# FFN down-projection seven-product steps: weight sums shared between Pool-queue accumulating DMAs and VectorE, with a new choice of steps and reordered copies

A Trainium2 kernel in raw Bass, reviewed for correctness before it was run.

## The reference

~~~python
import jax, jax.numpy as jnp
from jax import lax
import numpy as np
D_MODEL = 1024
BATCH = 1
SEQ = 256
DEPTH = 2
HEAD_DIM = 64
GROUP_HEADS = 4
GROUP_WIDTH = GROUP_HEADS * HEAD_DIM
N_GROUPS = 4
MIX_WIDTH = N_GROUPS * GROUP_WIDTH
ROPE_THETA = 10000.0
EPS = 1e-6
Q_BLOCK = 128
NEG = -1e30
MLA_Q_RANK = 192
MLA_KV_RANK = 128
MLA_NOPE = 64
MLA_ROPE = 32
MLA_V = 64
MLA_QK = MLA_NOPE + MLA_ROPE
SWA_KV_HEADS = 2
WINDOW = 128
MOBA_BLOCK = 256
MOBA_TOPK = 3
D_FF = 2816
CONV_WIDTH = 3
PLE_DIM = 256
SB_COLS = 3 * GROUP_WIDTH
MLA_COLS = MLA_Q_RANK + MLA_KV_RANK + MLA_ROPE
SWA_COLS = GROUP_WIDTH + 2 * SWA_KV_HEADS * HEAD_DIM
MOBA_COLS = 3 * GROUP_WIDTH
OFF_SB = 0
OFF_MLA = OFF_SB + SB_COLS
OFF_SWA = OFF_MLA + MLA_COLS
OFF_MOBA = OFF_SWA + SWA_COLS
N_IN = OFF_MOBA + MOBA_COLS
kernel_name = 'hybrid_parallel_head_groups_block'
def rms_norm(x, g):
    xf = x.astype(jnp.float32)
    y = xf * lax.rsqrt(jnp.mean(xf * xf, axis=-1, keepdims=True) + EPS)
    return (y * g.astype(jnp.float32)).astype(x.dtype)
def rope(x, pos):
    half = x.shape[-1] // 2
    inv = ROPE_THETA ** (-jnp.arange(half, dtype=jnp.float32) / half)
    ang = pos.astype(jnp.float32)[..., None] * inv
    cos = jnp.cos(ang)[:, :, None, :]
    sin = jnp.sin(ang)[:, :, None, :]
    xf = x.astype(jnp.float32)
    x1, x2 = xf[..., :half], xf[..., half:]
    return jnp.concatenate([x1 * cos - x2 * sin, x2 * cos + x1 * sin], axis=-1).astype(x.dtype)
def map_query_blocks(fn, q):
    B, S, H, d = q.shape
    nq = S // Q_BLOCK
    qb = q.reshape(B, nq, Q_BLOCK, H, d).transpose(1, 0, 2, 3, 4)
    out = lax.map(fn, (qb, jnp.arange(nq)))
    return out.transpose(1, 0, 2, 3, 4).reshape(B, S, H, out.shape[-1])
def stick_breaking_attn(q, k, v):
    S = q.shape[1]
    scale = q.shape[-1] ** -0.5
    kpos = jnp.arange(S)
    def block(args):
        qb, i = args
        qpos = i * Q_BLOCK + jnp.arange(Q_BLOCK)
        z = jnp.einsum('bqhd,bshd->bhqs', qb, k, preferred_element_type=jnp.float32) * scale
        mask = kpos[None, :] < qpos[:, None]
        log_beta = jax.nn.log_sigmoid(z)
        log_keep = jnp.where(mask, jax.nn.log_sigmoid(-z), 0.0)
        shifted = jnp.concatenate([log_keep[..., 1:], jnp.zeros_like(log_keep[..., :1])], axis=-1)
        tail = lax.cumsum(shifted, axis=3, reverse=True)
        w = jnp.where(mask, jnp.exp(log_beta + tail), 0.0).astype(v.dtype)
        return jnp.einsum('bhqs,bshd->bqhd', w, v)
    return map_query_blocks(block, q)
def causal_softmax_attn(q, k, v):
    S = q.shape[1]
    scale = q.shape[-1] ** -0.5
    kpos = jnp.arange(S)
    def block(args):
        qb, i = args
        qpos = i * Q_BLOCK + jnp.arange(Q_BLOCK)
        s = jnp.einsum('bqhd,bshd->bhqs', qb, k, preferred_element_type=jnp.float32) * scale
        s = jnp.where(kpos[None, :] <= qpos[:, None], s, NEG)
        pr = jax.nn.softmax(s, axis=-1).astype(v.dtype)
        return jnp.einsum('bhqs,bshd->bqhd', pr, v)
    return map_query_blocks(block, q)
def sliding_window_sink_attn(q, k, v, sinks):
    B, S, Hq, d = q.shape
    Hkv = k.shape[2]
    G = Hq // Hkv
    nb = S // WINDOW
    scale = d ** -0.5
    qb = q.reshape(B, nb, WINDOW, Hkv, G, d)
    kb = k.reshape(B, nb, WINDOW, Hkv, d)
    vb = v.reshape(B, nb, WINDOW, Hkv, d)
    pad = ((0, 0), (1, 0), (0, 0), (0, 0), (0, 0))
    kcat = jnp.concatenate([jnp.pad(kb, pad)[:, :-1], kb], axis=2)
    vcat = jnp.concatenate([jnp.pad(vb, pad)[:, :-1], vb], axis=2)
    s = jnp.einsum('bnqkgd,bnskd->bnkgqs', qb, kcat, preferred_element_type=jnp.float32) * scale
    qi = jnp.arange(WINDOW)[:, None] + WINDOW
    si = jnp.arange(2 * WINDOW)[None, :]
    band = (si <= qi) & (qi - si < WINDOW)
    has_prev = (jnp.arange(nb)[:, None, None] > 0) | (si[None] >= WINDOW)
    mask = band[None] & has_prev
    s = jnp.where(mask[None, :, None, None], s, NEG)
    sink = sinks.astype(jnp.float32).reshape(Hkv, G)[None, None, :, :, None, None]
    sink = jnp.broadcast_to(sink, s.shape[:-1] + (1,))
    pr = jax.nn.softmax(jnp.concatenate([s, sink], axis=-1), axis=-1)[..., :-1].astype(v.dtype)
    o = jnp.einsum('bnkgqs,bnskd->bnqkgd', pr, vcat)
    return o.reshape(B, S, Hq, d)
def moba_attn(q, k, v):
    B, S, H, d = q.shape
    nblk = -(-S // MOBA_BLOCK)
    s_pad = nblk * MOBA_BLOCK
    padw = ((0, 0), (0, s_pad - S), (0, 0), (0, 0))
    kblk = jnp.pad(k, padw).reshape(B, nblk, MOBA_BLOCK, H, d).transpose(0, 3, 1, 2, 4)
    vblk = jnp.pad(v, padw).reshape(B, nblk, MOBA_BLOCK, H, d).transpose(0, 3, 1, 2, 4)
    kmean = jnp.mean(kblk.astype(jnp.float32), axis=3)
    top = min(MOBA_TOPK, nblk)
    scale = d ** -0.5
    b_idx = jnp.arange(B)[:, None, None, None]
    h_idx = jnp.arange(H)[None, :, None, None]
    blk_ids = jnp.arange(nblk)
    def block(args):
        qb, i = args
        qh = qb.transpose(0, 2, 1, 3)
        own = (i * Q_BLOCK) // MOBA_BLOCK
        qpos = i * Q_BLOCK + jnp.arange(Q_BLOCK)
        gate = jnp.einsum('bhqd,bhnd->bhqn', qh.astype(jnp.float32), kmean)
        gate = jnp.where(blk_ids < own, gate, NEG)
        _, top_idx = lax.top_k(gate, top)
        valid = jnp.arange(top) < own
        ksel = kblk[b_idx, h_idx, top_idx]
        vsel = vblk[b_idx, h_idx, top_idx]
        s_sel = jnp.einsum('bhqd,bhqjsd->bhqjs', qh, ksel, preferred_element_type=jnp.float32) * scale
        s_sel = jnp.where(valid[:, None], s_sel, NEG)
        k_own = lax.dynamic_index_in_dim(kblk, own, axis=2, keepdims=False)
        v_own = lax.dynamic_index_in_dim(vblk, own, axis=2, keepdims=False)
        s_own = jnp.einsum('bhqd,bhsd->bhqs', qh, k_own, preferred_element_type=jnp.float32) * scale
        own_pos = own * MOBA_BLOCK + jnp.arange(MOBA_BLOCK)
        s_own = jnp.where(own_pos[None, :] <= qpos[:, None], s_own, NEG)
        n_sel = top * MOBA_BLOCK
        logits = jnp.concatenate([s_sel.reshape(B, H, Q_BLOCK, n_sel), s_own], axis=-1)
        pr = jax.nn.softmax(logits, axis=-1).astype(v.dtype)
        p_sel = pr[..., :n_sel].reshape(B, H, Q_BLOCK, top, MOBA_BLOCK)
        o = (jnp.einsum('bhqjs,bhqjsd->bhqd', p_sel, vsel)
             + jnp.einsum('bhqs,bhsd->bhqd', pr[..., n_sel:], v_own))
        return o.transpose(0, 2, 1, 3)
    return map_query_blocks(block, q)
def causal_depthwise_conv(u, w, b):
    C = u.shape[-1]
    y = lax.conv_general_dilated(u, w[:, None, :].astype(u.dtype), window_strides=(1,),
                                 padding=[(CONV_WIDTH - 1, 0)],
                                 dimension_numbers=('NWC', 'WIO', 'NWC'),
                                 feature_group_count=C)
    return y + b.astype(u.dtype)
def setup_inputs(seed: int = 0) -> dict:
    key = jax.random.key(seed)
    ks = jax.random.split(key, 32)
    f32 = jnp.float32
    def nrm(k, shape, fan_in):
        return jax.random.normal(k, shape, f32) * (fan_in ** -0.5)
    def gain(k, shape):
        return 1.0 + 0.05 * jax.random.normal(k, shape, f32)
    L = DEPTH
    return {
        'x': jax.random.normal(ks[0], (BATCH, SEQ, D_MODEL), f32),
        'p': jax.random.normal(ks[1], (DEPTH, BATCH, SEQ, PLE_DIM), f32),
        'positions': jnp.tile(jnp.arange(SEQ, dtype=jnp.int32)[None, :], (BATCH, 1)),
        'attn_norm': gain(ks[2], (L, D_MODEL)),
        'w_in': nrm(ks[3], (L, D_MODEL, N_IN), D_MODEL),
        'mla_q_norm': gain(ks[4], (L, MLA_Q_RANK)),
        'mla_w_uq': nrm(ks[5], (L, MLA_Q_RANK, GROUP_HEADS * MLA_QK), MLA_Q_RANK),
        'mla_kv_norm': gain(ks[6], (L, MLA_KV_RANK)),
        'mla_w_ukv': nrm(ks[7], (L, MLA_KV_RANK, GROUP_HEADS * (MLA_NOPE + MLA_V)), MLA_KV_RANK),
        'mla_q_gain': gain(ks[8], (L, MLA_QK)),
        'mla_k_gain': gain(ks[9], (L, MLA_QK)),
        'swa_q_gain': gain(ks[10], (L, HEAD_DIM)),
        'swa_k_gain': gain(ks[11], (L, HEAD_DIM)),
        'swa_sinks': 0.5 * jax.random.normal(ks[12], (L, GROUP_HEADS), f32),
        'moba_q_gain': gain(ks[13], (L, HEAD_DIM)),
        'moba_k_gain': gain(ks[14], (L, HEAD_DIM)),
        'group_norm': gain(ks[15], (L, MIX_WIDTH)),
        'w_o': nrm(ks[16], (L, MIX_WIDTH, D_MODEL), MIX_WIDTH * 2 * DEPTH),
        'ffn_norm': gain(ks[17], (L, D_MODEL)),
        'w_up': nrm(ks[18], (L, D_MODEL, 2 * D_FF), D_MODEL),
        'conv_w': nrm(ks[19], (L, CONV_WIDTH, 2 * D_FF), CONV_WIDTH),
        'conv_b': 0.01 * jax.random.normal(ks[20], (L, 2 * D_FF), f32),
        'w_down': nrm(ks[21], (L, D_FF, D_MODEL), D_FF * 2 * DEPTH),
        'ple_proj': nrm(ks[22], (L, PLE_DIM, D_MODEL), PLE_DIM * 2 * DEPTH),
        'ple_gate': nrm(ks[23], (L, D_MODEL, D_MODEL), D_MODEL),
    }
def reference(x, p, positions, attn_norm, w_in, mla_q_norm, mla_w_uq, mla_kv_norm, mla_w_ukv,
              mla_q_gain, mla_k_gain, swa_q_gain, swa_k_gain, swa_sinks, moba_q_gain, moba_k_gain,
              group_norm, w_o, ffn_norm, w_up, conv_w, conv_b, w_down, ple_proj, ple_gate):
    B, S, _ = x.shape
    H = GROUP_HEADS
    for i in range(DEPTH):
        h = rms_norm(x, attn_norm[i])
        proj = h @ w_in[i]
        sb = proj[..., OFF_SB:OFF_SB + SB_COLS].reshape(B, S, 3, H, HEAD_DIM)
        o_a = stick_breaking_attn(sb[:, :, 0], sb[:, :, 1], sb[:, :, 2])
        mla = proj[..., OFF_MLA:OFF_MLA + MLA_COLS]
        c_q = rms_norm(mla[..., :MLA_Q_RANK], mla_q_norm[i])
        c_kv = rms_norm(mla[..., MLA_Q_RANK:MLA_Q_RANK + MLA_KV_RANK], mla_kv_norm[i])
        k_pe = mla[..., MLA_Q_RANK + MLA_KV_RANK:]
        q_m = (c_q @ mla_w_uq[i]).reshape(B, S, H, MLA_QK)
        kv_m = (c_kv @ mla_w_ukv[i]).reshape(B, S, H, MLA_NOPE + MLA_V)
        k_m = jnp.concatenate([kv_m[..., :MLA_NOPE],
                               jnp.broadcast_to(k_pe[:, :, None, :], (B, S, H, MLA_ROPE))], axis=-1)
        v_m = kv_m[..., MLA_NOPE:]
        q_m = rms_norm(q_m, mla_q_gain[i])
        k_m = rms_norm(k_m, mla_k_gain[i])
        q_m = jnp.concatenate([q_m[..., :MLA_NOPE], rope(q_m[..., MLA_NOPE:], positions)], axis=-1)
        k_m = jnp.concatenate([k_m[..., :MLA_NOPE], rope(k_m[..., MLA_NOPE:], positions)], axis=-1)
        o_b = causal_softmax_attn(q_m, k_m, v_m)
        swa = proj[..., OFF_SWA:OFF_SWA + SWA_COLS]
        kvw = SWA_KV_HEADS * HEAD_DIM
        q_c = swa[..., :GROUP_WIDTH].reshape(B, S, H, HEAD_DIM)
        k_c = swa[..., GROUP_WIDTH:GROUP_WIDTH + kvw].reshape(B, S, SWA_KV_HEADS, HEAD_DIM)
        v_c = swa[..., GROUP_WIDTH + kvw:].reshape(B, S, SWA_KV_HEADS, HEAD_DIM)
        q_c = rope(rms_norm(q_c, swa_q_gain[i]), positions)
        k_c = rope(rms_norm(k_c, swa_k_gain[i]), positions)
        o_c = sliding_window_sink_attn(q_c, k_c, v_c, swa_sinks[i])
        mb = proj[..., OFF_MOBA:OFF_MOBA + MOBA_COLS].reshape(B, S, 3, H, HEAD_DIM)
        q_d = rope(rms_norm(mb[:, :, 0], moba_q_gain[i]), positions)
        k_d = rope(rms_norm(mb[:, :, 1], moba_k_gain[i]), positions)
        o_d = moba_attn(q_d, k_d, mb[:, :, 2])
        groups = jnp.stack([o_a.reshape(B, S, GROUP_WIDTH), o_b.reshape(B, S, GROUP_WIDTH),
                            o_c.reshape(B, S, GROUP_WIDTH), o_d.reshape(B, S, GROUP_WIDTH)], axis=2)
        groups = rms_norm(groups, group_norm[i].reshape(N_GROUPS, GROUP_WIDTH))
        x = x + groups.reshape(B, S, MIX_WIDTH) @ w_o[i]
        h = rms_norm(x, ffn_norm[i])
        u = causal_depthwise_conv(h @ w_up[i], conv_w[i], conv_b[i])
        x = x + (jax.nn.silu(u[..., :D_FF]) * u[..., D_FF:]) @ w_down[i]
        x = x + (p[i] @ ple_proj[i]) * jax.nn.sigmoid(x @ ple_gate[i])
    return x
_drawn_inputs = setup_inputs
def setup_inputs(seed=0):
    import zlib
    import numpy as np
    out = dict(_drawn_inputs(seed))
    spreads = {}
    factors = {'mla_q_norm': 4.667,
     'mla_q_gain': 4.278,
     'mla_k_gain': 4.526,
     'swa_q_gain': 4.066,
     'swa_k_gain': 4.485,
     'swa_sinks': 64.0,
     'moba_q_gain': 4.8,
     'moba_k_gain': 4.567,
     'conv_b': 8.0}
    for name, (base, spread) in spreads.items():
        noise = np.random.default_rng([zlib.crc32(name.encode()), seed]).standard_normal(out[name].shape)
        drawn = base * np.exp(spread * noise) if base else spread * noise
        out[name] = __import__('jax').numpy.asarray(drawn.astype(out[name].dtype))
    for name, factor in factors.items():
        out[name] = (out[name] * factor).astype(out[name].dtype)
    return out
~~~

## The kernel before

This version passed the check below.

Parts that the change does not touch are left out, as marked.

~~~python
from contextlib import ExitStack
import numpy as np
import concourse.bass as bass
from concourse import mybir
F32 = mybir.dt.float32
F32R = mybir.dt.float32r
BF16 = mybir.dt.bfloat16
I32 = mybir.dt.int32
ALU = mybir.AluOpType
ACT = mybir.ActivationFunctionType
AX = mybir.AxisListType
P = 128
D = 1024
SEQ = 256
DEPTH = 2
TT = SEQ // P
KT = D // P
H = 4
HD = 64
GW = H * HD
ROPE_THETA = 10000.0
EPS = 1e-6
NEG = -1e30
QR, KVR = 192, 128
NOPE, PE_DIM = 64, 32
QK = NOPE + PE_DIM
DFF = 2816
FT = DFF // P
PLE = 256
OFF_SB, OFF_MLA = 0, 3 * GW
OFF_SWA = OFF_MLA + QR + KVR + PE_DIM
OFF_MOBA = OFF_SWA + GW + 2 * 2 * HD
MLA_COLS = QR + KVR + PE_DIM
LAT_TWICE = 384
SB, MLA, SWA, MOBA = range(4)
G_FFN, G_GROUP = 0, D
S_SWAQ, S_SWAK, S_MOBAQ, S_MOBAK = 0, 64, 128, 192
S_MLAQ, S_MLAK = 256, 256 + QK
S_QN = S_MLAK + QK
S_KVN = S_QN + QR
S_SINK = S_KVN + KVR
S_ALL = S_SINK + H
S_ROW = -(-S_ALL // 16) * 16
RING = 3
DEEP = 6
(M_MLA_A, M_MLA_B, M_SB_Q, M_SB_K, M_SB_V, M_MOBA_A, M_MOBA_B, M_SWA_A, M_SWA_B, M_MOBA_V
 ) = range(10)
WIN_PARTS = [(OFF_MLA, MLA_COLS, 0, KT // 2), (OFF_MLA, MLA_COLS, KT // 2, KT // 2),
             (OFF_SB, 256, 0, KT), (OFF_SB + 256, 256, 0, KT), (OFF_SB + 512, 256, 0, KT),
             (OFF_MOBA, 512, 0, KT // 2), (OFF_MOBA, 512, KT // 2, KT // 2),
             (OFF_SWA, 512, 0, KT // 2), (OFF_SWA, 512, KT // 2, KT // 2),
             (OFF_MOBA + 512, 256, 0, KT)]
SWA_BANKS = (7, 2)
WO_ROWS = [(0, 2), (2, 2), (6, 1), (7, 1), (4, 2)]
GATE_ROWS = [(0, 2), (2, 2), (4, 2), (6, 1), (7, 1)]
U_WO = len(WIN_PARTS)
U_PROJ = U_WO + len(WO_ROWS)
U_FFN = U_PROJ + 1
U_POOL = U_FFN + 2
STEPS = FT // 2
SEVEN = (3, 5, 7, 9)
FEW = len(SEVEN)
DVE_FROM = 3
def eights(s):
    return s - sum(f < s for f in SEVEN)
def unit_up(s, half):
    return U_FFN + 2 * s + half
WHOLE = (M_MLA_A, M_MLA_B, U_PROJ)
HIGHS, LOWS = [0], [0]
for _u in range(U_POOL):
    HIGHS.append(HIGHS[-1] + (_u not in WHOLE and _u != M_SWA_B))
    LOWS.append(LOWS[-1] + (_u not in WHOLE and _u != U_WO))
U_DOWN = U_FFN + 2 * STEPS
U_GATE = U_DOWN + STEPS
UNITS = U_GATE + len(GATE_ROWS)
EARLY = 2
assert UNITS % DEEP == 0
MAGIC = 1.5 * 2.0 ** 23
TWO_PI = [6.28125, 0.0019353071693331003, 1.0253691153482577e-11]
SLOT = 2048
UP_AT = 32
COLS = ([n * w for _, w, _, n in WIN_PARTS] + [n * D for _, n in WO_ROWS]
        + [SLOT] * (U_GATE - U_PROJ) + [n * D for _, n in GATE_ROWS])
assert len(COLS) == UNITS and max(COLS) == SLOT
_at = [0]
def _cols(n):
    _at[0] += n
    return _at[0] - n
ST_X = _cols(8)
ST_L = _cols(8)
ST_PE = _cols(2)
ST_M = _cols(32)
ST_B = _cols(32)
ST_S = _cols(24)
RS_MLA, RS_MOBA, RS_SWA = _cols(8), _cols(8), _cols(8)
MX = _cols(8)
NB = _cols(8)
SNK = _cols(8)
DENS = [_cols(8) for _ in range(3)]
RDEN = _cols(8)
ST_G = _cols(16)
ST_ALL = _at[0]
GROUP_ORDER = [SB, MLA, MOBA, SWA]
PER_LAYER = {
    "x_squared": 8, "roots": 15, "mean_ready": 2, "up_first": 1, "hn_ready": 4, "xT_ready": 12, "hT_ready": 4, "roots_wide": 1, "row_root": 1,
    "xT_high": 12, "xT_low": 12, "pr_ready": 6, "squared": 7, "sums_ready": 4, "ssk_ready": 1,
    "lat_done": 2, "lat_T": 2, "cT_ready": 2, "mla_up": 2, "mla_up_ready": 4, "v_ready": 6,
    "mla_qk": 2, "mla_T": 2, "mT_ready": 4, "rrow_ready": 1, "up_high": 2, "up_low": 2, "cT_low": 2, "proj_high": 2, "proj_low": 2, "mla_high": 1, "mla_low": 1, "mla_a_high": 1, "mla_a_low": 1, "sbq_high": 1, "sbq_low": 1, "moba_qk": 1,
    "moba_T": 2, "mobaT_ready": 6, "swa_qk": 1, "swa_T": 2, "swaT_ready": 6, "sbT_ready": 3,
    "scores_ready": 9, "upper_rows": 3, "softmax_bias": 9, "sink_arg": 3,
    "sink_exp": 1, "probs_ready": 24, "probs_T": 9, "pt_ready": 7, "pv_ready": 4, "o_copied": 4, "o_T": 4, "pt_last": 2,
    "out_low": 1, "group_out": 3, "group_sq": 8, "group_done": 4, "sb_z": 3, "sb_abs": 3, "sb_exp": 3,
    "sb_log": 3, "sb_soft": 3, "sp_high": 3, "sp_low": 3, "sb_minus": 3, "sb_probs": 3, "groups_T": 4, "mix_ready": 4, "mix_low": 4,
    "wo_done": 3, "x_mid": 4, "low_copied": 2 * STEPS, "halves_summed": 2 * STEPS, "tap2": 4 * STEPS, "tap1": 4 * STEPS, "conv_done": 4 * STEPS,
    "silu": STEPS, "prod": STEPS, "g_high": STEPS - FEW, "g_low": STEPS - FEW,
    "w_sums": 4 * FEW, "a_sums": FEW, "a_rounded": FEW, "a_rest": FEW, "w_rounded": FEW, "w_rest": FEW,
    "down_low": STEPS - DVE_FROM, "sevens_done": 1, "sevens_copied": 2,
    "proj_done": 3, "pp_ready": 4, "down_done": 3, "x_mlp": 4, "gate_ready": 3, "sigmoid": 4, "ple_term": 4,
    "x_done": 4, "tables": 1, "sg_landed": 16, "uq_landed": 16, "uq2_landed": 32,
    "ukv_landed": 16, "conv_landed": 16, "p_landed": 16, "ng_landed": 16,
}
PAIRED = (0, 2, 1, 3)
GROUPED = (0, 1, 2, 3)
EVEN_ODD = ((slice(0, HD), slice(0, H, 2)), (slice(HD, P), slice(1, H, 2)))
LOW_HIGH = ((slice(0, HD), slice(0, 2)), (slice(HD, P), slice(2, H)))
PART_BANKS = (5, 4, 6)
PART_COLS = (slice(512, 1024), slice(0, 512), slice(1024, 1536))
PARTS = 3
AT_START, AT_MIDDLE, AT_GATE = (4, 5, 6, 7), (0, 1, 2, 3), (4, 5, 6, 7)
PROJ_BANKS = (4, 6, 5, 7)
def part_heads(order, part):
    if part == 1:
        return slice(0, H)
    heads = order[part:part + 2]
    return slice(H + heads[0], H + heads[1] + 1, heads[1] - heads[0])
def build(nc, x_in, p_cols, positions, w_in, w_uq, w_ukv, attn_cols, norm_gains,
          small_gains, w_o, w_up, conv_cols, w_down, ple_proj, ple_gate, out):
    with ExitStack() as ctx:
        def sb(name, shape, dt=F32):
            return ctx.enter_context(nc.sbuf_tensor(name, shape, dt))
        def sem(name):
            return ctx.enter_context(nc.semaphore(name))
        with nc.sbuf_tensor("raw", [P, DEEP, SLOT], F32) as raw:
            pass
        wl = sb("wl", [P, DEEP, SLOT], F32R)
        wh0 = sb("wh0", [P, SLOT + UP_AT], F32R)
        rope_c = sb("rope_c", [P, TT, HD])
# ... lines 148 to 160 left out
        with nc.sbuf_tensor("proj_h", [P, SLOT], F32R) as proj_h:
            pass
        hT = sb("hT", [P, KT, SEQ])
        with nc.sbuf_tensor("quarters", [P, 2, 1536], F32) as quarters:
# ... lines 165 to 170 left out
        with nc.sbuf_tensor("g_plain", [P, 2 * STEPS, 512], F32) as g_plain:
# ... lines 172 to 174 left out
        with nc.sbuf_tensor("g_late", [P, 2, STEPS - EARLY, 2, SEQ], F32R) as g_late:
# ... lines 176 to 178 left out
        with nc.sbuf_tensor("mT_r", [P, 2 * H * SEQ], F32R) as mT_r:
# ... lines 180 to 187 left out
        with nc.sbuf_tensor("pT_l", [P, 2, SEQ], F32R) as pT_l:
# ... lines 189 to 191 left out
        with nc.sbuf_tensor("a_high", [P, 2, 7 * P], F32R) as a_high:
            pass
        ng = sb("ng", [P, 2 * D])
        with nc.sbuf_tensor("uq_l", [P, 2, H * QK], F32R) as uq_l:
            pass
        uq = sb("uq", [P, 2, H * QK])
        with nc.sbuf_tensor("ukv_l", [P, H * 2 * HD], F32R) as ukv_l:
# ... lines 199 to 205 left out
        with nc.sbuf_tensor("pb_r", [P, 1536], F32R) as pb_r:
            pass
        pb = sb("pb", [P, 1536])
        with nc.sbuf_tensor("pt_r", [P, 1536], F32R) as pt_r:
# ... lines 210 to 223 left out
        ps = ctx.enter_context(nc.psum_tensor("ps", [P, 8, 512], F32))
# ... lines 225 to 275 left out
        F = {name: sem(name) for name in PER_LAYER}
# ... lines 277 to 291 left out
        def per_head(ap, width):
            return ap.unsqueeze(2).broadcast_to([P, ap.shape[1], width])
        def unit_done(eng, layer, u):
            eng.wait_ge(w_used, layer * UNITS + u + 1 + RING)
        def highs(layer, u):
            n = len(WHOLE) + 1
# ... lines 298 to 304 left out
        def _(sp):
            for t in range(TT):
                sp.dma_start(x[:, t, :], x_in[0, t * P:(t + 1) * P, :]).then_inc(x_landed[t], 16)
            for layer in range(DEPTH):
                base = before(layer)
                def load(src, u):
                    slot, k = u % DEEP, src.shape[1]
                    if layer or u >= DEEP:
                        sp.wait_ge(w_used, layer * UNITS + u - DEEP + 1 + RING)
                    sp.dma_start(raw[:, slot, 0:COLS[u]].rearrange("p (k n) -> p k n", k=k),
                                 src).then_inc(raw_landed[slot], 16)
                def rows(w, k, n):
                    return w[layer][k * P:(k + n) * P, :].rearrange("(k p) n -> p k n", p=P)
# ... lines 318 to 343 left out
        def _(pool):
# ... lines 345 to 370 left out
            for layer in range(DEPTH):
                base = before(layer)
                def low(u, done=ffn_l_made):
                    slot, n = u % DEEP, COLS[u]
                    pool.wait_ge(h_made, highs(layer, u))
                    pool.tensor_tensor(wl[:, slot, 0:n], raw[:, slot, 0:n],
                                       w_high(u)[:, 0:n].bitcast(F32), ALU.subtract
                                       ).then_inc(done, 1)
# ... lines 379 to 417 left out
                def make_tables():
                    for i, c in enumerate((S_SWAQ, S_SWAK, S_MOBAQ, S_MOBAK)):
                        def gain(a, n):
                            return sg[:, a:a + n].unsqueeze(1).broadcast_to([P, TT, n])
# ... lines 422 to 435 left out
                pool.wait_ge(F["sums_ready"], base["sums_ready"] + 2)
                ssk = stat(ST_M + 8, 8).rearrange("p (t h) -> p t h", t=TT)
                chained(pool.tensor_tensor(ssk, ssk, stat(ST_PE, 2).unsqueeze(2)
                                           .broadcast_to([P, TT, H]), ALU.add))
                chained(mean(ST_M, 16, QK))
                pool.tensor_tensor(stat(ST_M + 24, 8), stat(ST_M + 8, 8), neg_half[:, 0:8],
                                   ALU.pow).then_inc(F["roots"], 1)
                chained(pool.tensor_tensor(stat(ST_M + 16, 8), stat(ST_M, 8), neg_half[:, 0:8],
                                           ALU.pow))
                query_scale(RS_MLA, stat(ST_M + 16, 8).rearrange("p (t h) -> p t h", t=TT), QK)
                heads_root(ST_B, H, RS_MOBA, 3)
                low(U_WO, F["out_low"])
                heads_root(ST_S, 2, RS_SWA, 4, group=0)
                for n in range(1, 4):
                    group_root(n)
                for t in range(TT):
                    x_root(1, t)
                pool.wait_ge(F["hn_ready"], base["hn_ready"] + 4)
                for u in (*range(U_POOL, U_DOWN + DVE_FROM), *range(U_GATE, UNITS)):
                    low(u)
                if layer + 1 < DEPTH:
                    pool.wait_ge(F["sg_landed"], 16 * (layer + 2))
                    make_tables()
        @block.scalar
        def _(act):
            act.dma_start(gcol[:], attn_cols).then_inc(gcol_landed, 16)
            def x_square(i):
                t, c = quarter(i)
                return act.activation(hn[:, t, c], x[:, t, c], ACT.Square, scale=D ** -0.5,
                                      accum_out=stat(ST_X + i))
            for layer in range(DEPTH):
                base = before(layer)
                def high(u, halves=None):
                    slot, n, c = u % DEEP, COLS[u], 0
                    act.wait_ge(raw_landed[slot],
                                (layer * (UNITS // DEEP) + u // DEEP + 1) * 16)
                    last = u - RING
                    while last in WHOLE:
                        last -= RING
                    act.wait_ge(w_used, layer * UNITS + last + 1 + RING)
                    if halves:
                        c = n // 2
                        act.activation(w_high(u)[:, 0:c], raw[:, slot, 0:c], ACT.Copy
                                       ).then_inc(F[halves], 1)
                    act.activation(w_high(u)[:, c:n], raw[:, slot, c:n], ACT.Copy
                                   ).then_inc(h_made, 1)
                def x_high(n, banks, quarters=range(4)):
                    for k in quarters:
                        t, half = divmod(k, 2)
                        c = slice(4 * half, 4 * half + 4), slice(t * P, (t + 1) * P)
# ... lines 486 to 493 left out
                def latent_high(a, unit, layer, name):
                    n = COLS[unit]
                    act.wait_ge(raw_landed[unit], (layer * (UNITS // DEEP) + 1) * 16)
                    act.activation(a[:, 0:n], raw[:, unit, 0:n], ACT.Copy).then_inc(F[name], 1)
                def copied(dst, src, ready, n, done, **kw):
                    if ready == "unit":
                        unit_done(act, layer, n)
                    else:
                        act.wait_ge(F[ready], base[ready] + n)
                    act.activation(dst, src, ACT.Copy, **kw).then_inc(F[done], 1)
                def rooted(dst, src, t, name, n, done):
                    if name == "unit":
                        unit_done(act, layer, n)
                    else:
                        act.wait_ge(F[name], base[name] + n)
                    act.activation(dst, src, ACT.Identity, scale=stat(ST_X + 6 + t)
                                   ).then_inc(F[done], 1)
                def exps(g, rs, den, order=PAIRED, parts=range(PARTS)):
# ... lines 512 to 515 left out
                    for part in parts:
# ... lines 517 to 519 left out
                        w = (w.stop - w.start) // len(cols)
                        for i, col in enumerate(cols):
                            c = PART_COLS[part].start + i * w
                            act.activation(pb[:, c:c + w],
# ... lines 524 to 685 left out
                act.activation(pT_h[:], pT[:], ACT.Copy).then_inc(F["proj_high"], 1)
                act.wait_ge(raw_landed[U_PROJ % DEEP],
                            (layer * (UNITS // DEEP) + U_PROJ // DEEP + 1) * 16)
                act.activation(proj_h[:], raw[:, U_PROJ % DEEP, :], ACT.Copy
                               ).then_inc(F["proj_high"], 1)
                high(13)
# ... lines 692 to 714 left out
                def low_half(s, half):
                    bank = 4 * (1 - s % 2) + 2 * half
                    unit_done(act, layer, unit_up(s, half))
                    act.activation(low_halves[half], ps[:, bank:bank + 2, SEQ:2 * SEQ], ACT.Copy
                                   ).then_inc(F["low_copied"], 1)
# ... lines 720 to 729 left out
                    act.wait_ge(F["conv_done"], base["conv_done"] + s * 4 + 2)
                    act.activation(g, g, ACT.Silu).then_inc(F["silu"], 1)
                def product_high(s):
                    act.wait_ge(F["prod"], base["prod"] + s + 1)
                    act.activation(g_high(s), cv[s % 2][:, 0:2, :], ACT.Copy
                                   ).then_inc(F["g_high"], 1)
                def seven_high(i):
                    u = U_DOWN + SEVEN[i]
                    if i > 1:
                        unit_done(act, layer, U_DOWN + SEVEN[i - 2])
                    act.wait_ge(F["a_sums"], base["a_sums"] + i + 1)
                    act.activation(a_high[:, i % 2, 0:3 * P], g_flat(SEVEN[i], True)[:, P:4 * P],
                                   ACT.Copy)
                    act.activation(a_high[:, i % 2, 3 * P:7 * P], g_flat(SEVEN[i], False), ACT.Copy
                                   ).then_inc(F["a_rounded"], 1)
                    if i == 1:
                        act.wait_ge(F["prod"], base["prod"] + STEPS - 1)
                        act.wait_ge(F["g_low"], base["g_low"] + eights(STEPS - 1))
                    act.wait_ge(F["w_sums"], base["w_sums"] + 4 * i + 4)
                    act.activation(quarter_highs(i), quarters[:, i % 2], ACT.Copy
                                   ).then_inc(F["w_rounded"], 1)
                act.wait_ge(F["conv_landed"], base["conv_landed"] + 16)
                high(U_FFN + 2)
                for s in range(STEPS):
                    low_half(s, 0)
                    high(unit_up(s, 0) + 3)
                    if s and s - 1 not in SEVEN:
                        product_high(s - 1)
                    if s > 1 and s - 2 in SEVEN:
                        act.wait_ge(F["prod"], base["prod"] + s - 1)
                    elif s > 1:
                        act.wait_ge(F["g_low"], base["g_low"] + eights(s - 1))
                    taps(s, 0)
                    low_half(s, 1)
                    high(unit_up(s, 1) + 3)
                    silu(s)
                    taps(s, 1)
                product_high(STEPS - 1)
                for s in range(DVE_FROM, STEPS):
                    if s in SEVEN:
                        act.wait_ge(F["w_sums"], base["w_sums"] + 4 * SEVEN.index(s) + 2)
                    high(U_DOWN + s)
                    if s in SEVEN:
                        seven_high(SEVEN.index(s))
                high(U_GATE)
                act.wait_ge(F["sevens_done"], base["sevens_done"] + 1)
                for o, bank in ((both_sums, 6), (minus_both, 5)):
                    act.activation(o, ps[:, bank, :], ACT.Copy).then_inc(F["sevens_copied"], 1)
                high(U_GATE + 1)
                x_high(8, AT_GATE)
                for n in range(2, len(GATE_ROWS)):
                    high(U_GATE + n)
                if layer + 1 < DEPTH:
                    act.wait_ge(F["g_low"], base["g_low"] + STEPS - FEW)
                    latent_high(pt_r, M_MLA_B, layer + 1, "mla_high")
                    latent_high(pb_r, M_MLA_A, layer + 1, "mla_a_high")
                for b in range(4):
                    t, c = quarter(b)
                    if b < 3:
                        act.wait_ge(F["gate_ready"], base["gate_ready"] + b + 1)
                    else:
                        unit_done(act, layer, UNITS - 1)
                    act.activation(hn[:, t, c], ps[:, b, :], ACT.Sigmoid
                                   ).then_inc(F["sigmoid"], 1)
                    if layer + 1 < DEPTH and b:
                        act.wait_ge(F["x_done"], base["x_done"] + b)
                        x_square(b - 1).then_inc(F["x_squared"], 1)
        @block.tensor
        def _(pe):
# ... lines 799 to 804 left out
            for layer in range(DEPTH):
                base = before(layer)
                def unit(u):
                    if u in WHOLE:
                        pe.wait_ge(raw_landed[u % DEEP],
                                   (layer * (UNITS // DEEP) + u // DEEP + 1) * 16)
                    elif u == U_WO:
                        pe.wait_ge(F["out_low"], layer + 1)
                    elif u < U_POOL:
                        pe.wait_ge(l_made, lows(layer, u))
                    elif U_DOWN + DVE_FROM <= u < U_GATE:
                        pe.wait_ge(F["down_low"],
                                   base["down_low"] + u + 1 - U_DOWN - DVE_FROM)
                    else:
                        pe.wait_ge(ffn_l_made, ffn_lows(layer, u))
                    return u % DEEP, w_high(u)
                def split_product(dst, a_h, a_l, b_h, b_l, start, stop):
                    pe.matmul(dst, a_h, b_h, start=start, stop=False, skip_group_check=True)
                    pe.matmul(dst, a_h, b_l, start=False, stop=False, skip_group_check=True)
                    return pe.matmul(dst, a_l, b_h, start=False, stop=stop,
                                     skip_group_check=True)
                def project_tile(u, t, banks, col, quarters=None, part=None):
                    (slot, high), (_, w, k0, n) = unit(u), WIN_PARTS[u]
                    if quarters is not None:
                        pe.wait_ge(F["hT_ready"], base["hT_ready"] + 2 * t + quarters + 1)
                    for i in part or range(n):
                        k, c, tok = k0 + i, slice(i * w, (i + 1) * w), slice(t * P, (t + 1) * P)
                        o = ps[:, banks[t], col:col + w]
                        if u in WHOLE:
                            mm = pe.matmul(o, hT[:, k, tok], raw[:, slot, c], start=k == 0,
                                           stop=k == KT - 1, skip_group_check=True)
                        else:
                            mm = split_product(o, hT_h[:, k, tok], hT_l[:, k, tok],
                                               high[:, c], wl[:, slot, c], k == 0,
                                               k == KT - 1)
                    if t == TT - 1 and i == n - 1:
                        mm.then_inc(w_used, 1)
                def project(u, banks, col):
                    for t in range(TT):
                        project_tile(u, t, banks, col)
                def project_T(u, bank, columns=range(2), blocks=range(KT), halves=False):
                    slot, high = (u % DEEP, w_high(u)) if halves else unit(u)
                    for j in columns:
                        for k in blocks:
                            c = slice(k * 256 + j * P, k * 256 + (j + 1) * P)
                            mm = split_product(ps[:, bank, j * 256:(j + 1) * 256],
                                               high[:, c], wl[:, slot, c], hT_h[:, k, :],
                                               hT_l[:, k, :], j == 0 and k == 0, k == KT - 1)
                    if j == 1 and k == KT - 1:
                        mm.then_inc(w_used, 1)
                def x_T(src, banks, ready, quarters=range(4)):
                    for k in quarters:
                        t, half = divmod(k, 2)
                        if ready:
                            pe.wait_ge(F[ready[0]], base[ready[0]] + ready[1] + k + 1)
                        elif layer:
                            pe.wait_ge(F["x_done"], 4 * (layer - 1) + k + 1)
                        else:
# ... lines 863 to 1309 left out
                def down_seven(i):
# ... lines 1311 to 1318 left out
                    def product(bank, act, b_h, b_l, n):
                        c = slice(n * 512, (n + 1) * 512)
                        own = bank >= 4
                        return split_product(ps[:, bank, :], *act, b_h[:, c], b_l[:, c],
                                             own and i == 0, own and i == FEW - 1)
                    pe.wait_ge(F["a_rest"], base["a_rest"] + i + 1)
                    if i == 0:
                        pe.wait_ge(F["conv_done"], base["conv_done"] + 4 * STEPS)
# ... lines 1327 to 1330 left out
                    product(5, s1, high, low, 0)
                    pe.wait_ge(F["w_rest"], base["w_rest"] + i + 1)
                    high, low = quarter_highs(i), quarter_sums(i)
                    product(6, s2, high, low, 0)
                    mm = product(7, s3, high, low, 1)
                    if i == FEW - 1:
                        mm.then_inc(F["sevens_done"], 1)
                    product(1, a22, high, low, 2).then_inc(w_used, 1)
                for s in range(STEPS):
                    if s in SEVEN:
# ... lines 1341 to 1391 left out
        def _(dve):
# ... lines 1393 to 1441 left out
            for layer in range(DEPTH):
# ... lines 1443 to 1447 left out
                def norm(n):
                    for i in range(4):
# ... lines 1450 to 1454 left out
                        stt(hn[:, t, c], x[:, t, c], stat(ST_X + 6 + t), g, ALU.mult, ALU.mult
                            ).then_inc(F["hn_ready"], 1)
                def x_low(n, banks, quarters=range(4)):
                    for k in quarters:
                        t, half = divmod(k, 2)
# ... lines 1460 to 1464 left out
                        tt(l[o], src, h[o].bitcast(F32), ALU.subtract
                           ).then_inc(F["xT_low"], 1)
                def latent_low(o, a, unit, n, high, low):
                    dve.wait_ge(F[high], n)
                    c = slice(0, COLS[unit])
                    tt(o[:, c], raw[:, unit, c], a[:, c].bitcast(F32), ALU.subtract
                       ).then_inc(F[low], 1)
                def rotate(i, c, n):
                    w = HD // 2
# ... lines 1474 to 1483 left out
                def rotated(kh, name):
# ... lines 1485 to 1493 left out
                    tt(pr[:, 1, :, n], rot[:, :, n], tmp2[:, :, n], ALU.add
                       ).then_inc(F[name], 1)
                def low(u, halves=False):
                    slot, n, c = u % DEEP, COLS[u], 0
                    if halves:
# ... lines 1499 to 1505 left out
                def split_unit(u):
                    slot, n = u % DEEP, COLS[u]
                    dve.wait_ge(raw_landed[slot],
                                (layer * (UNITS // DEEP) + u // DEEP + 1) * 16)
                    unit_done(dve, layer, u - RING)
# ... lines 1511 to 1742 left out
                group_norm(1)
                low(11)
                probs_out(1)
                out_copied(2, 5)
                low(12)
                divided(2, 7, DENS[1])
                row_max(2, RS_SWA, GROUPED, S_SINK)
                group_norm(2)
                dve.wait_ge(F["proj_high"], base["proj_high"] + 2)
                tt(wl[:, U_PROJ % DEEP, :], raw[:, U_PROJ % DEEP, :], proj_h[:].bitcast(F32),
                   ALU.subtract).then_inc(F["proj_low"], 1)
                probs_out(2)
# ... lines 1755 to 1758 left out
                divided(3, 7, DENS[2])
                low(13)
                group_norm(3)
                low(14)
                group_low(3)
                def add_to_x(name, unit, done, quarters=range(4)):
                    for b in quarters:
                        t, c = quarter(b)
                        if b < 3:
                            dve.wait_ge(F[name], base[name] + b + 1)
                        else:
                            unit_done(dve, layer, unit)
                        tt(x[:, t, c], x[:, t, c], ps[:, b, :], ALU.add).then_inc(F[done], 1)
                low_part(U_FFN, 0)
# ... lines 1773 to 1779 left out
                x_low(4, AT_MIDDLE)
                low(U_FFN + 1)
                def summed(s, half):
                    bank = 4 * (1 - s % 2) + 2 * half
# ... lines 1784 to 1801 left out
                    dve.wait_ge(F["conv_done"], base["conv_done"] + s * 4 + 4)
                    o = g_flat(s, True).rearrange("p (k n) -> p k n", k=2) if s in SEVEN else g
                    tt(o, g, cv[s % 2][:, 2:4, :], ALU.mult).then_inc(F["prod"], 1)
                def product_low(s):
                    dve.wait_ge(F["g_high"], base["g_high"] + eights(s + 1))
                    tt(g_low(s), cv[s % 2][:, 0:2, :], g_high(s).bitcast(F32), ALU.subtract
                       ).then_inc(F["g_low"], 1)
                dve.wait_ge(F["conv_landed"], base["conv_landed"] + 16)
                for s in range(STEPS):
                    summed(s, 0)
                    if s and s - 1 not in SEVEN:
                        product_low(s - 1)
                    taps(s, 0)
                    summed(s, 1)
                    taps(s, 1)
                    product(s)
                product_low(STEPS - 1)
                def weight_sums(i):
                    u = U_DOWN + SEVEN[i]
                    slot = u % DEEP
                    dve.wait_ge(raw_landed[slot],
                                (layer * (UNITS // DEEP) + u // DEEP + 1) * 16)
                    unit_done(dve, layer, U_DOWN + SEVEN[i - 2] if i > 1 else U_DOWN - 1)
                    b12, b11, b22, b21 = (raw[:, slot, n * 512:(n + 1) * 512] for n in range(4))
                    t2, t3, t4 = (quarters[:, i % 2, n * 512:(n + 1) * 512]
                                  for n in range(3))
                    tt(t3, b12, b22, ALU.add).then_inc(F["w_sums"], 1)
                    for n, (o, one, two) in enumerate(((b12, b12, b11), (t2, b12, b22),
                                                       (t4, t2, b21))):
                        tt(o, one, two, ALU.add).then_inc(F["w_sums"], 1)
                        if n < 2:
                            dve.wait_ge(F["w_sums"], base["w_sums"] + 4 * i + n + 2)
                def act_sums(i):
                    dve.wait_ge(F["prod"], base["prod"] + SEVEN[i] + 1)
                    a21, a11, a22, a12 = (g_flat(SEVEN[i], True)[:, n * P:(n + 1) * P]
                                          for n in range(4))
                    s1, s2, s3, s4 = (g_flat(SEVEN[i], False)[:, n * P:(n + 1) * P]
                                      for n in range(4))
                    chained(tt(s1, a21, a22, ALU.subtract))
                    tt(s3, a11, a21, ALU.subtract)
                    chained(tt(s2, s1, a11, ALU.subtract))
                    tt(s4, a12, s2, ALU.add).then_inc(F["a_sums"], 1)
                def act_rest(i):
                    dve.wait_ge(F["a_rounded"], base["a_rounded"] + i + 1)
                    rounded = a_high[:, i % 2].bitcast(F32)
                    s = SEVEN[i]
                    raw_a, sums_a = (g(s).rearrange("p k n -> p (k n)") for g in (g_high, g_low))
                    tt(raw_a[:, P:4 * P], g_flat(s, True)[:, P:4 * P], rounded[:, 0:3 * P],
                       ALU.subtract)
                    tt(sums_a, g_flat(s, False), rounded[:, 3 * P:7 * P], ALU.subtract
                       ).then_inc(F["a_rest"], 1)
                def weight_rest(i):
                    dve.wait_ge(F["w_rounded"], base["w_rounded"] + i + 1)
                    o = quarter_sums(i)
                    tt(o, quarters[:, i % 2], quarter_highs(i).bitcast(F32), ALU.subtract
                       ).then_inc(F["w_rest"], 1)
                def down_low(s):
                    u = U_DOWN + s
                    slot = u % DEEP
                    dve.wait_ge(h_made, highs(layer, u))
                    tt(wl[:, slot], raw[:, slot], w_high(u).bitcast(F32), ALU.subtract
                       ).then_inc(F["down_low"], 1)
                for s in range(DVE_FROM, STEPS):
                    if s + 1 in SEVEN and s > DVE_FROM:
                        weight_sums(SEVEN.index(s + 1))
                        act_sums(SEVEN.index(s + 1))
                    elif s in SEVEN and s == DVE_FROM:
                        weight_sums(0)
                        act_sums(0)
                    down_low(s)
                    if s in SEVEN:
                        act_rest(SEVEN.index(s))
                        weight_rest(SEVEN.index(s))
                dve.wait_ge(F["sevens_copied"], base["sevens_copied"] + 2)
                parts = [x[:, t, c] for t, c in map(quarter, range(4))]
                chained(tt(both_sums, both_sums, ps[:, 4, :], ALU.add))
                chained(tt(minus_both, minus_both, both_sums, ALU.subtract))
                tt(parts[2], parts[2], minus_both, ALU.add)
                chained(tt(both_sums, both_sums, ps[:, 7, :], ALU.add))
                chained(tt(parts[1], parts[1], both_sums, ALU.add))
                chained(tt(minus_both, minus_both, ps[:, 7, :], ALU.subtract))
                tt(parts[0], parts[0], minus_both, ALU.add)
                chained(tt(parts[3], parts[3], ps[:, 4, :], ALU.add))
                add_to_x("down_done", U_GATE - 1, "x_mlp")
                x_low(8, AT_GATE)
                if layer + 1 < DEPTH:
                    latent_low(wl[:, M_MLA_B], pt_r, M_MLA_B, layer + 2, "mla_high", "mla_low")
                    latent_low(mT_r, pb_r, M_MLA_A, layer + 1, "mla_a_high", "mla_a_low")
                for b in range(4):
# ... lines 1891 to 1895 left out
                    tt(x[:, t, c], x[:, t, c], hn[:, t, c], ALU.add).then_inc(F["x_done"], 1)
                    if layer + 1 < DEPTH and b == 2:
                        turned(layer + 1, 0)
                        turned(layer + 1, 1)
def kernel(x, p, positions, attn_norm, w_in, mla_q_norm, mla_w_uq, mla_kv_norm, mla_w_ukv,
           mla_q_gain, mla_k_gain, swa_q_gain, swa_k_gain, swa_sinks, moba_q_gain, moba_k_gain,
           group_norm, w_o, ffn_norm, w_up, conv_w, conv_b, w_down, ple_proj, ple_gate):
    import concourse.bacc as bacc
    from concourse.bass_utils import run_bass_kernel_spmd
# ... lines 1905 to 1914 left out
    arrays = {"x_in": a["x"], "p_cols": p_cols, "positions": a["positions"].reshape(TT, P).T, "w_in": a["w_in"],
              "w_uq": a["mla_w_uq"], "w_ukv": a["mla_w_ukv"], "attn_cols": attn_cols, "norm_gains": norm_gains,
              "small_gains": small, "w_o": a["w_o"], "w_up": a["w_up"], "conv_cols": conv_cols,
              "w_down": a["w_down"], "ple_proj": a["ple_proj"], "ple_gate": a["ple_gate"]}
    arrays = {k: np.ascontiguousarray(v) for k, v in arrays.items()}
    nc = bacc.Bacc("TRN2", target_bir_lowering=False, num_devices=1,
                   dynamic_dma_scratch_size=1024)
    args = [nc.dram_tensor(k, v.shape, mybir.dt.from_np(v.dtype), kind="ExternalInput").ap()
            for k, v in arrays.items()]
    out = nc.dram_tensor("out", (1, SEQ, D), F32, kind="ExternalOutput").ap()
# ... lines 1925 to 1928 left out
~~~

## The change

The change takes two of the four weight sums of each seven-product down-projection step off VectorE. The Pool queue now builds `t1` in the raw weight slot and `t3` in `quarters` with accumulating DMAs from `w_down`, and VectorE only forms `t2` and `t4`. The seven-product steps move from (3, 5, 7, 9) to (3, 5, 7, 8). The last of them then ends two ordinary steps early, and ScalarE copies its banks out before it splits the first gate unit.

~~~diff
--- before.py
+++ after.py
@@ -57,9 +57,9 @@
 U_PROJ = U_WO + len(WO_ROWS)
 U_FFN = U_PROJ + 1
 U_POOL = U_FFN + 2
 STEPS = FT // 2
-SEVEN = (3, 5, 7, 9)
+SEVEN = (3, 5, 7, 8)
 FEW = len(SEVEN)
 DVE_FROM = 3
 def eights(s):
     return s - sum(f < s for f in SEVEN)
@@ -112,9 +112,9 @@
     "out_low": 1, "group_out": 3, "group_sq": 8, "group_done": 4, "sb_z": 3, "sb_abs": 3, "sb_exp": 3,
     "sb_log": 3, "sb_soft": 3, "sp_high": 3, "sp_low": 3, "sb_minus": 3, "sb_probs": 3, "groups_T": 4, "mix_ready": 4, "mix_low": 4,
     "wo_done": 3, "x_mid": 4, "low_copied": 2 * STEPS, "halves_summed": 2 * STEPS, "tap2": 4 * STEPS, "tap1": 4 * STEPS, "conv_done": 4 * STEPS,
     "silu": STEPS, "prod": STEPS, "g_high": STEPS - FEW, "g_low": STEPS - FEW,
-    "w_sums": 4 * FEW, "a_sums": FEW, "a_rounded": FEW, "a_rest": FEW, "w_rounded": FEW, "w_rest": FEW,
+    "w_sums": 2 * FEW, "b12_landed": 16 * FEW, "t1_made": 16 * FEW, "t3_made": 16 * FEW, "a_sums": FEW, "a_rounded": FEW, "a_rest": FEW, "w_rounded": FEW, "w_rest": FEW,
     "down_low": STEPS - DVE_FROM, "sevens_done": 1, "sevens_copied": 2,
     "proj_done": 3, "pp_ready": 4, "down_done": 3, "x_mlp": 4, "gate_ready": 3, "sigmoid": 4, "ple_term": 4,
     "x_done": 4, "tables": 1, "sg_landed": 16, "uq_landed": 16, "uq2_landed": 32,
     "ukv_landed": 16, "conv_landed": 16, "p_landed": 16, "ng_landed": 16,
@@ -450,9 +450,28 @@
                     group_root(n)
                 for t in range(TT):
                     x_root(1, t)
                 pool.wait_ge(F["hn_ready"], base["hn_ready"] + 4)
-                for u in (*range(U_POOL, U_DOWN + DVE_FROM), *range(U_GATE, UNITS)):
+                def weight_sums(i):
+                    u = U_DOWN + SEVEN[i]
+                    slot = u % DEEP
+                    b1, b2 = (w_down[layer][k * P:(k + 1) * P, :]
+                              for k in (2 * SEVEN[i], 2 * SEVEN[i] + 1))
+                    t3 = quarters[:, i % 2, 512:1024]
+                    unit_done(pool, layer, U_DOWN + SEVEN[i - 2] if i > 1 else U_DOWN - 1)
+                    pool.dma_start(t3, b1[:, 0:512]).then_inc(F["b12_landed"], 16)
+                    pool.wait_ge(raw_landed[slot],
+                                 (layer * (UNITS // DEEP) + u // DEEP + 1) * 16)
+                    pool.dma_start(raw[:, slot, 0:512], b1[:, 512:1024], accum_op=ALU.add
+                                   ).then_inc(F["t1_made"], 16)
+                    pool.wait_ge(F["b12_landed"], base["b12_landed"] + 16 * (i + 1))
+                    pool.dma_start(t3, b2[:, 0:512], accum_op=ALU.add
+                                   ).then_inc(F["t3_made"], 16)
+                for u in range(U_POOL, U_DOWN + DVE_FROM):
+                    low(u)
+                for i in range(FEW):
+                    weight_sums(i)
+                for u in range(U_GATE, UNITS):
                     low(u)
                 if layer + 1 < DEPTH:
                     pool.wait_ge(F["sg_landed"], 16 * (layer + 2))
                     make_tables()
@@ -744,9 +763,9 @@
                                    ).then_inc(F["a_rounded"], 1)
                     if i == 1:
                         act.wait_ge(F["prod"], base["prod"] + STEPS - 1)
                         act.wait_ge(F["g_low"], base["g_low"] + eights(STEPS - 1))
-                    act.wait_ge(F["w_sums"], base["w_sums"] + 4 * i + 4)
+                    act.wait_ge(F["w_sums"], base["w_sums"] + 2 * i + 2)
                     act.activation(quarter_highs(i), quarters[:, i % 2], ACT.Copy
                                    ).then_inc(F["w_rounded"], 1)
                 act.wait_ge(F["conv_landed"], base["conv_landed"] + 16)
                 high(U_FFN + 2)
@@ -766,16 +785,17 @@
                     taps(s, 1)
                 product_high(STEPS - 1)
                 for s in range(DVE_FROM, STEPS):
                     if s in SEVEN:
-                        act.wait_ge(F["w_sums"], base["w_sums"] + 4 * SEVEN.index(s) + 2)
+                        act.wait_ge(F["t1_made"],
+                                    base["t1_made"] + 16 * (SEVEN.index(s) + 1))
                     high(U_DOWN + s)
                     if s in SEVEN:
                         seven_high(SEVEN.index(s))
-                high(U_GATE)
                 act.wait_ge(F["sevens_done"], base["sevens_done"] + 1)
                 for o, bank in ((both_sums, 6), (minus_both, 5)):
                     act.activation(o, ps[:, bank, :], ACT.Copy).then_inc(F["sevens_copied"], 1)
+                high(U_GATE)
                 high(U_GATE + 1)
                 x_high(8, AT_GATE)
                 for n in range(2, len(GATE_ROWS)):
                     high(U_GATE + n)
@@ -1816,22 +1836,15 @@
                     taps(s, 1)
                     product(s)
                 product_low(STEPS - 1)
                 def weight_sums(i):
-                    u = U_DOWN + SEVEN[i]
-                    slot = u % DEEP
-                    dve.wait_ge(raw_landed[slot],
-                                (layer * (UNITS // DEEP) + u // DEEP + 1) * 16)
-                    unit_done(dve, layer, U_DOWN + SEVEN[i - 2] if i > 1 else U_DOWN - 1)
-                    b12, b11, b22, b21 = (raw[:, slot, n * 512:(n + 1) * 512] for n in range(4))
+                    slot = (U_DOWN + SEVEN[i]) % DEEP
                     t2, t3, t4 = (quarters[:, i % 2, n * 512:(n + 1) * 512]
                                   for n in range(3))
-                    tt(t3, b12, b22, ALU.add).then_inc(F["w_sums"], 1)
-                    for n, (o, one, two) in enumerate(((b12, b12, b11), (t2, b12, b22),
-                                                       (t4, t2, b21))):
-                        tt(o, one, two, ALU.add).then_inc(F["w_sums"], 1)
-                        if n < 2:
-                            dve.wait_ge(F["w_sums"], base["w_sums"] + 4 * i + n + 2)
+                    dve.wait_ge(F["t3_made"], base["t3_made"] + 16 * (i + 1))
+                    tt(t2, t3, raw[:, slot, 512:1024], ALU.add).then_inc(F["w_sums"], 1)
+                    dve.wait_ge(F["w_sums"], base["w_sums"] + 2 * i + 1)
+                    tt(t4, t2, raw[:, slot, 1536:2048], ALU.add).then_inc(F["w_sums"], 1)
                 def act_sums(i):
                     dve.wait_ge(F["prod"], base["prod"] + SEVEN[i] + 1)
                     a21, a11, a22, a12 = (g_flat(SEVEN[i], True)[:, n * P:(n + 1) * P]
                                           for n in range(4))
@@ -1861,14 +1874,11 @@
                     dve.wait_ge(h_made, highs(layer, u))
                     tt(wl[:, slot], raw[:, slot], w_high(u).bitcast(F32), ALU.subtract
                        ).then_inc(F["down_low"], 1)
                 for s in range(DVE_FROM, STEPS):
-                    if s + 1 in SEVEN and s > DVE_FROM:
-                        weight_sums(SEVEN.index(s + 1))
-                        act_sums(SEVEN.index(s + 1))
-                    elif s in SEVEN and s == DVE_FROM:
-                        weight_sums(0)
-                        act_sums(0)
+                    if s in SEVEN:
+                        weight_sums(SEVEN.index(s))
+                        act_sums(SEVEN.index(s))
                     down_low(s)
                     if s in SEVEN:
                         act_rest(SEVEN.index(s))
                         weight_rest(SEVEN.index(s))
~~~

## The check

The check is the build for the chip, then a run in the instruction-level simulator with its race detector on. The run must end, and the outputs must be finite and agree with the reference within bounds. The ways it can end:

A. it passes
B. a data race: two accesses to the same memory (SBUF, PSUM or DRAM) that nothing orders, a PSUM bank conflict among them
C. a semaphore race: a wait that different increments can meet, or an increment or clear that is not ordered with a wait and can change what the wait sees
D. deadlock or hang: instructions wait on each other for ever, whether the build finds the cycle, the simulator stops, or the run times out
E. NaN or inf turns up in an output or on the way
F. wrong values: finite, but they differ from the reference by more than the check allows
G. a read of memory that was never written or still holds another tile's data, or an access out of bounds
H. the build refuses the kernel: no space, an operand or instruction that the hardware rules do not allow, or a check of the builder such as low-precision accumulation
I. the chip stops the program with an error

## The review, before the run

**Constants.** `U_DOWN` = 38, `U_GATE` = 49 and `UNITS` = 54. The seven-product units are 41, 43, 45 and 46, in slots 5, 1, 3 and 4.

**Algebra: safe.** Slot quarters are b12, b11, b22, b21. `t1` = b12+b11 is built in columns 0:512, and `t3` = b12+b22. Then `t2` = t3+b11 and `t4` = t2+b21, the same sums as before up to rounding order. The DRAM rows `2 * SEVEN[i]` and the next one match the unit's load.

**Raw slot: safe.**
- Pool waits on `raw_landed[slot]` before the `t1` accumulate. For unit 41 that is 7 loads in layer 0, which is correct.
- ScalarE waits on `t1_made` before `high(U_DOWN + s)`. VectorE's in-place `down_low` follows through `h_made`.
- VectorE reads only columns 512:1024 and 1536:2048, ordered by `raw_landed` → Pool → `t3_made`.

**`quarters`: ordering looks safe.**
- Pool's `unit_done` is the wait VectorE used to make, and VectorE inherits it through `t3_made`.
- The plain b12 copy is waited on by `b12_landed` before the accumulate touches the same bytes.
- `x_high(8)` comes after `high(U_GATE + 1)`, which waits for unit 47 and so covers unit 46.
- What else shares the `quarters` bytes is in omitted lines. The old wait on unit 37 suggests operands of the up matmuls.

**Counts: safe.**
- `w_sums` gets 2 per step and 8 per layer, which is `2 * FEW`. ScalarE waits for `2 * i + 2` and VectorE for `2 * i + 1`.
- The three new semaphores get 64 per layer, as declared.
- `eights(10)` stays 6 (steps 0, 1, 2, 4, 6, 9). `g_high` and `g_low` stay 7.

**Deadlock: none found.** Pool's trip 2 needs unit 41 and trip 3 needs unit 43. VectorE finishes the work for each before it waits on that trip's `t3_made`. The moved `high(U_GATE)` waits for unit 46 and for its own load. `sevens_done` needs nothing from the gate units.

**PSUM.** Banks 4 to 7 are finished at `sevens_done`. Steps 9 and 10 should go to banks 0 to 3, so the earlier copies from banks 5 and 6 look safe.

**Builder.** Accumulation is legal on the Pool queue. Each transfer is 128 rows of 2 KiB, about 9 write descriptors per engine. `dynamic_dma_scratch_size=1024` is small but seems enough.

**Least trusted: several accumulates in flight on one completion semaphore.** All four `t1` DMAs increment `F["t1_made"]`, and all four `t3` accumulates increment `F["t3_made"]`. Pool waits for the completion of neither. In order, it does this:
1. issue b12(0);
2. issue t1(0);
3. wait for `b12_landed` ≥ 16;
4. issue t3(0);
5. issue b12(1), once unit 37 is done, which already holds;
6. issue t1(1), once unit 43 has landed;
7. wait for `b12_landed` ≥ 32;
8. issue t3(1).

The load of unit 43 depends on unit 37, not on t1(0). b12(0) was issued before t1(0), so its landing says nothing about t1(0). Nothing therefore orders the completion of t1(0) before the issue of t1(1).

ScalarE's wait for `t1_made` ≥ 16 is meant for t1(0), but it can be met by a mix of increments from t1(0) and t1(1).

Trip 2's wait for unit 41 proves only trip 0 complete, so trips 1 and 2 can overlap. Trips 2 and 3 can overlap likewise.

The Trainium skill's DMA page says a DMA's 16 counts come from engines that finish independently. It says two DMAs in flight on one semaphore can pass a wait early, and asks for one semaphore per in-flight slot. Sharing the Pool queue does not repair this.

The older `raw_landed[slot]` and `x_landed[t]` respect the rule: `raw_landed[slot]` is per slot and gated by `w_used`, and `x_landed[t]` is per tile. `b12_landed` also respects it, because Pool waits on it before the next use. In simulated time t1(0) probably lands first and the values come out right, so the race detector would be what stops the run.

The case for passing is a detector that treats same-queue DMAs as completing in order.

Chances: A 22%, B 7%, C 60%, D 2%, E 1%, F 2%, G 1%, H 4%, I 1%.

Forecast: C

## The result

The version failed with a semaphore race.

~~~text
SemaphoreRace: Pool (I-473) increments semaphore 207:t1_made from 16 to 32 and is not ordered after Activation (I-1163)'s wait for it >= 16, which can be met by Pool (I-467) (incremented it to 16) and also by this update: on hardware the wait may pass after either.
~~~

## The repair

A later version passed the same check. Against the failing version:

~~~diff
--- before.py
+++ after.py
@@ -460,18 +460,20 @@
                     unit_done(pool, layer, U_DOWN + SEVEN[i - 2] if i > 1 else U_DOWN - 1)
                     pool.dma_start(t3, b1[:, 0:512]).then_inc(F["b12_landed"], 16)
                     pool.wait_ge(raw_landed[slot],
                                  (layer * (UNITS // DEEP) + u // DEEP + 1) * 16)
                     pool.dma_start(raw[:, slot, 0:512], b1[:, 512:1024], accum_op=ALU.add
                                    ).then_inc(F["t1_made"], 16)
                     pool.wait_ge(F["b12_landed"], base["b12_landed"] + 16 * (i + 1))
                     pool.dma_start(t3, b2[:, 0:512], accum_op=ALU.add
                                    ).then_inc(F["t3_made"], 16)
+                    for name in ("t1_made", "t3_made"):
+                        pool.wait_ge(F[name], base[name] + 16 * (i + 1))
                 for u in range(U_POOL, U_DOWN + DVE_FROM):
                     low(u)
                 for i in range(FEW):
                     weight_sums(i)
                 for u in range(U_GATE, UNITS):
                     low(u)
                 if layer + 1 < DEPTH:
                     pool.wait_ge(F["sg_landed"], 16 * (layer + 2))
                     make_tables()
~~~

## Why

**The fault.** In the new Pool function `weight_sums(i)`, each trip issues an accumulating DMA that ends in `.then_inc(F["t1_made"], 16)`, and a second that ends in `.then_inc(F["t3_made"], 16)`. No line of the function waits for either to complete. The next trip issues two more DMAs on the same two semaphores.

**The order of events.** The semaphore `t1_made` has one kind of incrementer. The message says I-467 brought it to 16 and I-473 took it from 16 to 32. They are therefore the `t1` DMAs of trips 0 and 1 in the first layer, for units 41 and 43. The wait of I-1163 for >= 16 fits `16 * (SEVEN.index(s) + 1)` with `s` = 3 and a base of 0, so it is ScalarE's wait before it splits unit 41.

Three waits stand in Pool's code between those two DMAs or just before the second:

- `F["b12_landed"]` for 16. That copy was issued before the trip 0 `t1` DMA, so its landing says nothing about `t1`.
- `unit_done` for `U_DOWN - 1`, the same unit in trips 0 and 1, which trip 0 had already met.
- `raw_landed` for unit 43. Its load waits for unit 37 (43 - `DEEP`), not for unit 41.

So trip 1's DMA can be in flight together with trip 0's. Neither is held until ScalarE has passed its wait, and ScalarE's wait for 16 can be reached with increments of both. That is the message: the wait "can be met by Pool (I-467)" and "also by this update".

**The repair.** These two lines, at the end of each trip, remove it:

`for name in ("t1_made", "t3_made"):`
`pool.wait_ge(F[name], base[name] + 16 * (i + 1))`

Pool now issues the `t1` DMA of trip `i + 1` only after all 16 counts of trip `i` have arrived. A value of 16 above the base can then come only from trip 0. ScalarE may still reach its wait when the value is already 32, but that is harmless, because trip 0's data has landed by then. The lines cure the fault: they order the two increments and do not merely hide them from the check. They add no wait on another engine beyond those that Pool already makes.

The `t3_made` half guards VectorE's `dve.wait_ge(F["t3_made"], ...)` in the same way. The tool stopped at `t1_made`, so no run shows that `t3_made` would have been reported. By the code the case is weaker than for `t1`: Pool issues trip 1's `t3` accumulate after waiting for trip 1's `b12`, a copy issued behind trip 0's `t3` accumulate on the same queue. A repair with only the `t1_made` wait is not run.

**Lines that have nothing to do with it.** The new `SEVEN`, the later place of `high(U_GATE)`, the halved `w_sums` and VectorE's merged loop all stay in the version that passed. `b12_landed` needed no change, because Pool already waits for it before the next trip's copy.

**Not settled.** The failing run stopped at the race, so its values are unknown. What the extra waits cost in time is not shown.

## On a chip

It could do harm. The Trainium skill's page "DMA: Bandwidth & Descriptors" says that each of the 16 engines posts its count independently, and reports stale partitions on trn2 when two DMAs in flight shared one semaphore. ScalarE could then split a weight slot before every partition had its sum, and the products would be wrong with no error; this kernel was not run on a chip.

## The review in hindsight

The forecast and the cause were both right. The deciding step was to list Pool's instructions over two trips and test each wait for what it proves: "b12(0) was issued before t1(0), so its landing says nothing about t1(0)", together with the load of unit 43 depending on unit 37. The tool named that pair of trips on `t1_made`.

There is one real flaw of consistency. The raw slot is headed "safe" because "ScalarE waits on `t1_made` before `high(U_DOWN + s)`". That line leans on a wait that the last section shows does not prove that the trip's own DMA has landed. That verdict should have been held back until `t1_made` had been counted over neighbouring trips. The order that VectorE is said to inherit "through `t3_made`" does hold: `16 * (i + 1)` counts need at least one from trip `i` or later, which Pool issues after that trip's `unit_done`.

The review also said that the values probably come out right in simulated time. No run shows that.

## What to carry to other kernels

When work moves from an engine to DMAs issued in a loop, ask of each completion semaphore whether trip `i + 1` can be issued before trip `i` has landed; if it can, a wait for trip `i` may be met in part by counts of trip `i + 1`. For each wait between the two DMAs, write down what it proves: the landing of a transfer issued earlier, or of a load on another queue that did not itself wait for the DMA in question, does not prove that DMA complete. Where a wait is meant for one trip alone, wait for the full count before the semaphore is used again, as the repair does, or give each DMA in flight its own semaphore, as the skill page advises.
